# A change to a kernel

A Trainium2 kernel in raw Bass. Each change is traced through the code before it is run; then its result is given, and at the end why.

## The inputs

From the reference program:

~~~python
D_MODEL = 1024
BATCH = 1
SEQ = 256
DEPTH = 2
CHUNK = 64
Q_BLOCK = 128
HEAD_DIM = 64
N_HEADS_TOTAL = D_MODEL // HEAD_DIM
N_HEADS_B = N_HEADS_TOTAL // 4
N_HEADS_A = (N_HEADS_TOTAL - N_HEADS_B) // 2
N_HEADS_C = N_HEADS_TOTAL - N_HEADS_A - N_HEADS_B
DIFF_QK_DIM = HEAD_DIM // 2
DIFF_V_DIM = HEAD_DIM
WIDTH_A = N_HEADS_A * HEAD_DIM
WIDTH_B = N_HEADS_B * DIFF_V_DIM
WIDTH_C = N_HEADS_C * HEAD_DIM
B_QK_WIDTH = N_HEADS_B * 2 * DIFF_QK_DIM
D_MIX = WIDTH_A + WIDTH_B + WIDTH_C
IN_COLS = 3 * WIDTH_A + 2 * B_QK_WIDTH + WIDTH_B + 3 * WIDTH_C
LEFT_CHUNKS = 8
BAND = (LEFT_CHUNKS + 1) * CHUNK
REL_CLIP = 128
D_FF = 2816
NORM_EPS = 1e-6
NEG_INF = -1e30
FFN_RESIDUAL_WEIGHT = 0.5
MEM_LEN = 256
NSA_HEADS = 8
NSA_GROUPS = 2
NSA_HEAD_DIM = 64
CMP_BLOCK = 32
CMP_STRIDE = 16
CMP_HIDDEN = 4 * NSA_HEAD_DIM
SEL_BLOCK = 64
N_SEL = 16
WINDOW = 512
NSA_QBLOCK = 64
FORCE_SCORE = 1e4
GLA_HEADS = 4
GLA_HEAD_DK = 64
GLA_HEAD_DV = 128
GLA_RANK = 16
GLA_TAU = 16.0
def setup_inputs(seed=0):
    out = dict(first_inputs(seed))
    for name, value in second_inputs(seed + 1).items():
        if name != "x":
            out[name + "_2"] = value
    return out
def setup_inputs(seed=0):
    import zlib
    import numpy as np
    out = dict(_drawn_inputs(seed))
    spreads = {}
    factors = {'diff_lambda_q1': 3.687,
     'diff_lambda_k1': 8.0,
     'mem_2': 2.956,
     'ln_mix_2': 8.0,
     'b_merge_2': 8.0,
     'nsa_q_norm_2': 8.0,
     'nsa_k_norm_2': 8.0,
     'cmp_pe_2': 30.772,
     'gla_b_gate_2': 8.0,
     'gla_norm_2': 8.0,
     'mem_norm_2': 8.0,
     'mem_w_kv_2': 2.824,
     'mem_q_norm_2': 8.0,
     'mem_k_norm_2': 8.0,
     'ln_mlp_2': 5.934}
    for name, (base, spread) in spreads.items():
        noise = np.random.default_rng([zlib.crc32(name.encode()), seed]).standard_normal(out[name].shape)
        drawn = base * np.exp(spread * noise) if base else spread * noise
        out[name] = jnp.asarray(drawn.astype(out[name].dtype))
    for name, factor in factors.items():
        out[name] = (out[name] * factor).astype(out[name].dtype)
    return out
~~~

## The kernel

This version passes the check below. Parts that the changes do not touch are left out, as marked.

~~~python
import math
from collections import Counter
from contextlib import ExitStack
from dataclasses import dataclass
from typing import Any
import numpy as np
import concourse.bass as bass
from concourse import mybir
F32 = mybir.dt.float32
F32R = mybir.dt.float32r
I32 = mybir.dt.int32
ALU = mybir.AluOpType
ACT = mybir.ActivationFunctionType
AX = mybir.AxisListType
P = 128
S = 256
MT = S // P
D = 1024
KD = D // P
L = 2
EPS = 1e-6
# ... lines 22 to 29 stand in the diff
COLS1 = 3072
QKV_A, QKV_B, QKV_C = 768 + 1152, 0, 768
OUT_ORDER = (3, 4, 5, 6, 7, 0, 1, 2)
FFN_PIECES = FFN_STRIPS * 6
PIECES1 = 2 * FFN_PIECES + COLS1 // 512 * 4 + KD
MLP_STRIPS = 4096 // 512
N_CMP = 15
PIECES2 = 2 * 4 + 13 * 4 + 12 + KD + MLP_STRIPS * 8
PIECES = L * (PIECES1 + PIECES2)
LEVELS = (128, 64, 32, 16, 8, 4, 2, 1)
SCORE, TURNED, OUT = (4, 5), 6, 7
SEG = ((0, P), (P, S))
BLOCKS = (0, P, 2 * P)
HEAD_COL = {"stick": QKV_C, "band": QKV_A}
NSA_UNITS = 17
Y1_EVENT = {3: 1, 4: 1, 5: 2, 6: 3, 7: 4, 0: 5, 1: 6, 2: 7}
Y2_EVENT = {0: 1, 1: 2, 2: 3, 3: 4, 8: 5, 9: 6, 10: 7, 11: 8, 4: 9, 5: 9, 6: 10, 7: 10}
def mix1_order():
    order, work = [], []
    def between(n=1):
        for _ in range(n):
            if work:
                order.append(work.pop(0))
    diff = [("qk", "diff")] + [("unit", "diff", t) for t in range(10)] + [("diff_norm", i) for i in range(3)]
    stick = [("qk", "stick")] + [("unit", "stick", t) for t in range(8)]
    band = [("qk", "band")] + [("unit", "band", t) for t in range(8)]
    for i in range(COLS1 // 512):
        for j in range(4):
            order.append(("strip", i, j))
            if j < 3:
                between()
        order.append(("take", i))
        work += {0: diff, 3: stick, 5: band}.get(i, [])
        between(min(i, 2))
    made = {3: 1, 4: 1, 5: 2, 6: 3, 7: 4, 0: 5, 1: 6, 2: 7}
    ready = lambda: sum(s in order for s in (("diff_norm", 2),)) + sum(
        ("unit", k, t) in order for k in ("stick", "band") for t in (3, 5, 7))
    for i, kt in enumerate(OUT_ORDER[:-2]):
        while ready() < made[kt]:
            between()
        order.append(("rows", i, kt))
        between()
    between(len(work))
    order.append(("last_rows",))
    return order
STRIPS2 = ("nk", "nq", "z3", "mk", "mq", "mv", "gqk", "gv") + ("merge",) * 6 + ("gr",)
Y2_TILE = {2: 0, 1: 4, 0: 8}
BRANCHES = (2, 0, 1)
ROWS2 = {2: 0, 0: 0, 1: 4}
def mix2_work():
    windows, prep, mem, memory_in, gla, nsa = (
        [(name, i) for i in range(9)] for name in ("windows", "prep", "mem", "memory_in", "gla", "nsa"))
    cmp = [("cmp", k // 4, k % 4) for k in range(8)]
    mu = [("mem_unit", t) for t in range(6)]
    gu = [[("gla_unit", hp, t) for t in range(5)] for hp in range(2)]
    decay = [[("decay", hp, i) for i in range(4)] for hp in range(2)]
    nu = [("nsa_unit", t) for t in range(NSA_UNITS + 2)]
    none = ()
    return {
        "nk": (none, none, none, none),
        "nq": (none, [memory_in[0]], none, [memory_in[1]]),
        "z3": ([prep[0], windows[0]], [memory_in[2]], [prep[1], windows[1]], [prep[2]]),
        "mk": (none, [prep[3]], none, [cmp[0], mem[0]]),
        "mq": ([cmp[1], mem[1]], [cmp[2], mem[2]], [cmp[3], mem[3]], [cmp[4], mem[4]]),
        "mv": ([mem[8], cmp[5], mem[5]], [cmp[6], mem[6]], [cmp[7], ("take_cmp",), mem[7]], [mu[0]]),
        "gqk": ([mu[1], nsa[0]], [mu[2]], [mu[3], nsa[1]], [nsa[6], nsa[2]]),
        "gv": ([mu[4], nsa[3]], [gla[0]], [mu[5], nsa[4]], [gla[1], nsa[5]]),
        ("merge", 0): ([nu[0], gla[2]], [decay[0][0]], [nu[1], decay[0][1]], [decay[0][2]]),
        ("merge", 1): ([nu[2], decay[0][3]], [nu[3]], [gu[0][0]], [nu[4]]),
        ("merge", 2): ([gu[0][1]], [nu[5]], [gu[0][2]], [nu[6]]),
        ("merge", 3): ([gu[0][3]], [nu[7]], [gu[0][4], decay[1][0]], [nu[8], decay[1][1]]),
        ("merge", 4): ([nu[9], decay[1][2]], [nu[10]], [nu[11], decay[1][3]], [nu[12]]),
        ("merge", 5): ([gu[1][0]], [nu[13]], [gu[1][1]], [nu[14]]),
        "gr": ([gu[1][2]], [nu[15]], [gu[1][3]], [nu[16]]),
        ("rows", 2): ([nu[17], gu[1][4]], [nu[18]], [gla[3]], [gla[4]]),
        ("rows", 0): ([gla[5]], [gla[6]], [gla[7]], none),
        ("rows", 1): (none, none),
    }
def mix2_order():
    order, merges, work = [], 0, mix2_work()
    for i, name in enumerate(STRIPS2):
        behind = work[(name, merges) if name == "merge" else name]
        merges += name == "merge"
        for j in range(4):
            order.append(("strip", i, j))
            if j == 3:
                order.append(("take", i))
            order += behind[j]
    for b in BRANCHES:
        for i, steps in enumerate(work["rows", b]):
            order.append(("rows", b, i))
            if b == 2 and i < 3:
                order.append(("gate", BRANCHES[i]))
            if i == 3:
                order += [("branch", b, m) for m in range(MT)]
            order += steps
    order.append(("last_branch",))
    return order
def mix2_pieces():
    steps = [step for step in mix2_order() if step[0] in ("strip", "rows")]
    return {step: i for i, step in enumerate(steps)}
@dataclass
class Memory:
    nc: Any
    T: dict
    raw: Any
    hi: Any
    lo: Any
    x: Any
    h_hi: Any
    h_lo: Any
    y_hi: Any
    y_lo: Any
    big: Any
    memkv: Any
    soft: Any
    qT: Any
    kT: Any
    consts: Any
    special: Any
    extra: Any
    small: Any
    psum: Any
def f32(a):
    return a.bitcast(F32)
def flat(a):
    return a.rearrange("p a b -> p (a b)")
def tiles(a):
    return a.rearrange("p (m c) -> p m c", m=MT)
SEMAPHORES = (
    "hi", "lo", "used",
    "x_in0", "x_in1", "const", "rot", "pre", "par", "mem_in", "masks", "angles", "stored", "w1_0", "w1_1",
    "xt", "xhi", "xlo",
    "ss", "var", "guess", "rstd",
    "silu", "prod", "turned", "yhi", "ylo",
    "f", "fss", "fguess", "x",
    "z0", "z1", "z2", "z3", "z4", "z5",
    "qkt", "qk", "score", "mn", "exp", "prob", "pturn", "pt", "o", "rowtile",
    "lsub", "logw", "w",
    "lamp", "lame", "ob_read", "ob_sq", "ob", "obt", "y1hi", "y1lo",
    "z_nk", "z_mk", "z_mv", "z_nq", "z_mq", "z_gr", "z_z3", "z_gqk", "z_gv", "z_cmp", "z_merge",
    "gains", "mkey", "nsq", "rotated",
    "doubled", "wt", "wsum", "hidden",
    "cpe", "cdve", "cact", "gclip", "gexp",
    "cmin", "cshift", "cexp", "cprob", "cturn", "cpt",
    "glt", "glow", "gate", "gabs", "gsig", "gsum", "diff", "decay", "eb", "gread", "att", "go", "og",
    "gscaled", "gt",
    "y2hi", "y2lo", "sigmoid", "branch", "merged",
    "act", "dve",
)
# ... lines 180 to 190 stand in the diff
        y_hi=sb("y_hi", [P, 12, S], F32R),
        y_lo=sb("y_lo", [P, 12, S], F32R),
        big=sb("big", [P, 12904]),
        memkv=sb("memkv", [P, MT, 1024]),
        soft=sb("soft", [P, 2, 2, 512]),
        qT=sb("qT", [P, 4, S]),
        kT=sb("kT", [P, 4, S]),
        consts=sb("consts", [P, 1024]),
        special=sb("special", [P, 5888]),
        extra=sb("extra", [P, 2048]),
        small=sb("small", [P, 512]),
        psum=stack.enter_context(nc.psum_tensor("psum", [P, 8, 512], F32)),
    )
class Views:
    def __init__(self, M):
        big, special, extra, consts, small = M.big, M.special, M.extra, M.consts, M.small
        at = [0]
        def cell(n):
            at[0] += n
            assert at[0] <= 500, at
            return small[:, at[0] - n:at[0]]
        self.ident = consts[:, 0:128]
        self.tri = consts[:, 128:256]
        self.ones = consts[:, 256:384]
        self.ones2 = consts[:, 256:512]
        self.strict = consts[:, 512:640]
        self.causal = consts[:, 640:896]
        self.cmp_table = consts[:, 896:928].rearrange("p (m n) -> p m n", m=MT)
        self.cmp_valid = consts[:, 928:960].rearrange("p (m n) -> p m n", m=MT)
        self.own_values = consts[:, 960:968]
        self.own_keys = consts[0:32, 968:970]
        self.work_act = tiles(big[:, 0:1024])
        self.work_prod = tiles(big[:, 1024:2048])
        self.work_sq = tiles(big[:, 2048:4096])
        self.work_post = tiles(big[:, 4096:6144])
        self.x_cells = (cell(2), cell(2), cell(2))
        self.scale = self.x_cells[2]
        self.f_cells = (cell(2), cell(2), cell(2), cell(2))
        self.eps = cell(1)
        self.inv_freq = cell(8)
        self.pre1 = special[:, 3328:3376].rearrange("p (l i k) -> p l i k", l=L, i=3)
        self.pre2 = special[:, 5600:5648].rearrange("p (l i k) -> p l i k", l=L, i=3)
        self.pos_i = small[:, 500:503].bitcast(I32)
        self.pos_f = small[:, 504:507]
        self.trig_flat = extra[:, 1872:1920]
        self.trig = self.trig_flat.rearrange("p (f m i) -> p f m i", f=2, m=3)
        self.hid = [extra[:, 512 + 128 * i:640 + 128 * i] for i in range(3)]
        self.stat = [[cell(8) for _ in range(3)] for _ in range(2)]
        self.z1 = tiles(big[:, 0:6144])
        self.post = [big[:, 6144 + 1024 * i:7168 + 1024 * i] for i in range(3)]
        self.band = big[:, 9216:10752].rearrange("p (h k) -> p h k", h=NA)
        self.alibi = special[:, 0:1024].rearrange("p (h k) -> p h k", h=NB)
        self.lam_in = special[:, 1056:1184].rearrange("p (i k) -> p i k", i=4)
        self.lam_c = special[:, 1184:1186]
        self.subln = special[:, 1216:1280]
        self.lam_t = special[:, 1280:1312]
        self.ob = special[:, 1536:2048]
        self.ob2 = special[:, 2048:2560]
        self.lb = [special[:, 2560 + 384 * i:2944 + 384 * i] for i in range(2)]
        self.lams = cell(8)
        self.c_ratio = [cell(2), cell(2)]
        self.r0 = cell(8)
        self.ob_cells = (cell(8), cell(8), cell(8))
        self.masks_flat = special[:, 0:1024]
        self.masks = self.masks_flat.rearrange("p (i q) -> p i q", i=8)
        self.b_merge = special[:, 1024:4096]
        self.gain12 = special[:, 4096:4864]
        self.gla_gain = special[:, 4864:4865]
        self.w2 = special[:, 4992:5248].rearrange("p (k e d) -> p k e d", k=2, e=2)
        self.w_gate = special[0:16, 5248:5504]
        self.pe_rows = special[:, 5504:5536].rearrange("p (k j) -> p k j", k=2)
        self.b_gate = special[:, 5560:5562]
        self.mem_gain = special[:, 5568:5570]
        self.cmp_gain = special[0:32, 5824:5888]
        self.znq = tiles(big[:, 0:2048])
        self.zz = tiles(big[:, 2048:2640])
        self.gqk = tiles(big[:, 2640:3664])
        self.gv = tiles(big[:, 3664:4688])
        self.gr = tiles(big[:, 4688:5712])
        self.mq = tiles(big[:, 5712:6736])
        self.merge = tiles(big[:, 6736:12880])
        self.windows = [big[:, 6736 + 512 * kv:7248 + 512 * kv] for kv in range(2)]
        self.w1 = [[a[:, at:at + 1024] for a, at in places] for places in (
            ((big, 2640), (big, 3664), (big, 4688), (extra, 0)), ((big, 7760), (big, 8784), (big, 10832), (big, 11856)))]
        self.doubled = big[:, 9808:10832]
        self.gla_q = [big[:, 1408 + 256 * i:1664 + 256 * i] for i in range(2)]
        self.gla_k = [M.kT[:, 2 + i, :] for i in range(2)]
        self.gla_z, self.gla_sum = (
            a.rearrange("p (a t) -> p a t", a=2) for a in (big[:, 5712:6224], extra[:, 512:1024]))
        self.decays = [big[:, at:at + 1024].rearrange("p (l t) -> p l t", l=4) for at in (4688, 5712)]
        self.gla_prod = big[:, 0:1024]
        self.att = [big[:, 1024 + 128 * i:1152 + 128 * i] for i in range(2)]
        self.att_off = big[:, 1280:1408]
        self.merged = self.merge[:, :, 2 * D:3 * D]
        self.q_buf = M.memkv[:, :, :].rearrange("p m c -> p (m c)").rearrange("p (l t) -> p l t", l=8)
        self.softf = M.soft[:, :, :, :].rearrange("p a b c -> p (a b c)")
        self.mem_sq, self.head_sq = [flat(M.qT), flat(M.kT)], tiles(self.softf[:, 1024:2048])
        self.vb = extra[:, 0:512]
        self.hid_rows = extra[0:32, 0:512]
        self.hid_rep = extra[:, 896:1152].rearrange("p (e c) -> p e c", e=2)
        self.kb = extra[0:32, 1152:1280]
        self.kbd = extra[:, 1280:1312]
        self.pc = extra[:, 1312:1568]
        self.pct = extra[:, 1568:1824]
        self.gates = extra[:, 1824:1872].rearrange("p (m c) -> p m c", m=MT)
        self.glow = self.pct[0:16, :]
        self.kcn = extra[0:32, 1920:1984]
        self.tmp32 = extra[0:32, 1984:2048]
        self.tmp_v = self.hid[1][:, 0:64]
        self.mn16, self.sum16, self.inv16 = cell(16), cell(16), cell(16)
        self.cells24 = (cell(24), cell(24), cell(24))
        self.cells8 = (cell(8), cell(8), cell(8))
        self.m_cells = (cell(2), cell(2), cell(2))
        self.k_cells = (cell(8), cell(8), cell(8))
        self.c_cells = (cell(1), cell(1), cell(1))
        self.dests = {"nk": self.znq[:, :, 512:1024], "nq": self.znq[:, :, 0:512], "mq": self.mq, "z3": self.zz,
                      "gqk": self.gqk, "gv": self.gv, "mk": M.memkv[:, :, 0:512], "mv": M.memkv[:, :, 512:1024]}
    def qk_jobs(self, kind, M):
        if kind == "diff":
            return [(self.z1, QKV_B + 128 * i, M.qT[:, i, :], -32.0 ** -0.5) for i in range(2)] + [
                (self.z1, QKV_B + 256 + 128 * i, M.kT[:, i, :], 1.0) for i in range(2)]
        if kind in HEAD_COL:
            col, scale = HEAD_COL[kind], -0.125 if kind == "band" else 0.125
            return [(self.z1, col + 128 * i, M.qT[:, i, :], scale) for i in range(3)] + [
                (self.z1, col + 384 + 128 * i, M.kT[:, i, :], 1.0) for i in range(3)]
        if kind == "mem_q":
            return [(self.mq, P * h, M.qT[:, h, :], self.mem_gain[:, 0:1]) for h in range(4)]
        if kind == "mem_k":
            return [(M.memkv, P * h, M.kT[:, h, :], self.mem_gain[:, 1:2]) for h in range(4)]
        if kind == "gla":
            return [(self.gqk, P * i, self.gla_q[i], 0.125) for i in range(2)] + [
                (self.gqk, 256 + P * i, self.gla_k[i], 1.0) for i in range(2)]
        return [(self.znq, 512, M.kT[:, 0, :], 1.0), (self.znq, 640, M.kT[:, 1, :], 1.0)] + [
            (self.znq, P * j, M.qT[:, j, :], -0.125) for j in range(4)]
def sp_program(M, V, sem, landed):
    sp, T = M.nc.sync, M.T
    n = Counter()
    def piece():
        c = n["piece"]
# ... lines 330 to 336 stand in the diff
            piece()
        sp.dma_start(target, source).then_inc(sem[name], 16)
    def first_mixer(layer):
        if layer:
            sp.wait_ge(sem["x"], 12 * layer)
        for i in range(3):
            load(V.post[i], T["post1"][layer, i].partition_broadcast(P))
        load(M.special[:, 0:1024], T["special1"])
        load(V.lam_in, T["lams"][layer].partition_broadcast(P))
        load(V.lam_c, T["lam_const"][layer].partition_broadcast(P))
        load(V.subln, T["subln"][layer].partition_broadcast(P))
        load(V.band, T["band"][layer])
    def second_mixer(layer):
        if layer == 0:
            sp.wait_ge(sem["xlo"], 8 * 3 * L)
            load(V.masks_flat, T["masks"], "masks")
        else:
            sp.wait_ge(sem["x"], 4 * (3 * L + 2 * layer - 1))
        for target, name in ((V.w2, "w2"), (V.w_gate, "w_gate"), (V.pe_rows, "pe"), (V.b_gate, "b_gate")):
            load(target, T[name][layer])
        load(V.gla_gain, T["gla_gain"][layer].rearrange("(p o) -> p o", o=1))
        load(V.mem_gain, T["mem_gain"][layer])
        for target, name in ((V.b_merge, "b_merge"), (V.gain12, "gain12")):
            load(target, T[name][layer].partition_broadcast(P))
        load(V.cmp_gain, T["cmp_gain"][layer].partition_broadcast(32))
        load(M.memkv[:, :, :], T["mem"].rearrange("b (m p) d -> p (b m) d", p=P), "mem_in")
    for layer in range(L):
        for _ in range(8):
            piece()
        first_mixer(layer)
        while n["piece"] < layer * PIECES1 + PIECES1 - FFN_PIECES + 8:
            piece()
        if layer == L - 1:
            second_mixer(0)
        while n["piece"] < (layer + 1) * PIECES1:
            piece()
    for layer in range(L):
        while n["piece"] < L * PIECES1 + layer * PIECES2 + 8:
            piece()
        for kv in range(2):
            for i, target in enumerate(V.w1[kv]):
                piece()
                sp.dma_start(target, T["w1"][layer, kv, i]).then_inc(sem[f"w1_{kv}"], 16)
        while n["piece"] < L * PIECES1 + (layer + 1) * PIECES2 - 8 * MLP_STRIPS + 8:
            piece()
        if layer + 1 < L:
            second_mixer(layer + 1)
        while n["piece"] < L * PIECES1 + (layer + 1) * PIECES2:
            piece()
def in_mixer(c):
    block, at = divmod(c, PIECES1) if c < L * PIECES1 else divmod(c - L * PIECES1, PIECES2)
    if c < L * PIECES1:
        return FFN_PIECES - 4 <= at < PIECES1 - FFN_PIECES + 4 or at >= PIECES1 - 4
    return at < PIECES2 - 8 * MLP_STRIPS + 4 or at >= PIECES2 - 4
def pool_program(M, sem):
    pool = M.nc.gpsimd
    for c in range(PIECES):
        slot = c % RING
        pool.wait_ge(sem["hi"], c + 1)
        parts = 4 if in_mixer(c) else 1
        for i in range(parts):
            w = slice(i * PIECE // parts, (i + 1) * PIECE // parts)
            t = pool.tensor_tensor(M.lo[:, slot, w], M.raw[:, slot, w], f32(M.hi[:, slot, w]), ALU.subtract)
        t.then_inc(sem["lo"], 1)
def pe_program(M, V, sem):
    pe, psum, hi, lo = M.nc.tensor, M.psum, M.hi, M.lo
    h_hi, h_lo, y_hi, y_lo, soft, qT, kT = M.h_hi, M.h_lo, M.y_hi, M.y_lo, M.soft, M.qT, M.kT
    n = Counter()
    free = {0: None, 1: None, "turned": None, "out": None}
    def nxt(name, k=1):
        n[name] += k
        return n[name]
    def wait_free(bank):
        if free[bank]:
            pe.wait_ge(sem[free[bank][0]], free[bank][1])
    def product(out, lhs_hi, lhs_lo, rhs_hi, rhs_lo, start, stop):
        pe.matmul(out, lhs_hi, rhs_hi, start=start, stop=False)
        pe.matmul(out, lhs_hi, rhs_lo, start=False, stop=False)
        return pe.matmul(out, lhs_lo, rhs_hi, start=False, stop=stop)
    def strip_piece(c, j, a_hi, a_lo, bank, feats=None):
        pe.wait_ge(sem["lo"], c + 1)
        slot = c % RING
        if feats is not None:
            pe.wait_ge(sem["xlo"], 8 * feats + 4 + j + 1)
        for i in range(2):
            k = 2 * j + i
            for m in range(MT):
                w = slice(i * 512, i * 512 + 512)
                t = product(psum[:, bank + m, :], a_hi[:, k, m * P:m * P + P], a_lo[:, k, m * P:m * P + P],
                            hi[:, slot, w], lo[:, slot, w], k == 0, k == KD - 1)
        t.then_inc(sem["used"], 1)
    def rows_tile(c, m, kt, a_hi, a_lo, bank, start, stop):
        slot = c % RING
        for i in range(2):
            w = slice(i * 512, i * 512 + 512)
            t = product(psum[:, bank + 2 * m + i, :], a_hi[:, kt, m * P:m * P + P], a_lo[:, kt, m * P:m * P + P],
                        hi[:, slot, w], lo[:, slot, w], start, stop)
        return t
    def rows(c, kt, a_hi, a_lo, bank, start, stop=False):
        pe.wait_ge(sem["lo"], c + 1)
        for m in range(MT):
            t = rows_tile(c, m, kt, a_hi, a_lo, bank, start, stop)
        t.then_inc(sem["used"], 1)
    def last_rows(c, kt, n_kt, a_hi, a_lo, bank):
        for m in range(MT):
            for i in range(n_kt):
                if m == 0:
                    pe.wait_ge(sem["lo"], c + i + 1)
                t = rows_tile(c + i, m, kt + i, a_hi, a_lo, bank, False, i == n_kt - 1)
                if m:
                    t.then_inc(sem["used"], 1)
            if m == 0:
                t.then_inc(sem["f"], 1)
    def turned_tile(src, m, pairs, banks, ready, until):
        f = n["feats"]
        for pair in pairs:
            if ready == "x_in":
                pe.wait_ge(sem[f"x_in{m}"], 16)
            elif ready and pair % 2 == 0:
                pe.wait_ge(sem[ready], until + 2 * m + pair // 2 + 1)
            if m:
                pe.wait_ge(sem["xlo"], 8 * f + pair + 1)
            for i in range(2):
# ... lines 460 to 462 left out
    def enter(src, banks, ready, until, c, tile_piece, pair_of):
        f = n["feats"]
        turned_tile(src, 0, range(4), banks, ready, until)
        for m in range(MT):
            for j in range(4):
                pe.wait_ge(sem["lo"], c + j + 1)
                pe.wait_ge(sem["xlo"], 8 * f + 4 * m + pair_of(j) + 1)
                t = tile_piece(c + j, m, j)
                if m:
                    t.then_inc(sem["used"], 1)
# ... lines 473 to 475 left out
    def strip_tile(c, m, j):
        slot = c % RING
        for i in range(2):
            k, w = 2 * j + i, slice(i * 512, i * 512 + 512)
            t = product(psum[:, m, :], h_hi[:, k, m * P:m * P + P], h_lo[:, k, m * P:m * P + P],
                        hi[:, slot, w], lo[:, slot, w], k == 0, k == KD - 1)
# ... lines 482 to 660 left out
    def mix2(layer, c0):
# ... lines 662 to 832 left out
        for step in mix2_order():
# ... lines 834 to 849 left out
            elif what == "cmp":
                kv, j = step[1:]
                if j == 0:
                    pe.wait_ge(sem["wsum"], 2 * layer + kv + 1)
                    pe.wait_ge(sem[f"w1_{kv}"], 64 * layer + 64)
                if kv == 0 and j == 0:
                    wait_free("out")
                for jj in range(4):
                    k = 4 * j + jj
                    t = pe.matmul(psum[0:32, OUT, kv * 256:kv * 256 + 256], V.windows[kv][:, 32 * k:32 * k + 32],
                                  V.w1[kv][j][:, jj * 256:jj * 256 + 256], start=k == 0, stop=k == 15)
                if kv and j == 3:
# ... lines 862 to 864 left out
            elif what == "windows":
                kv = step[1]
                pe.wait_ge(sem["doubled"], layer + 1)
                pe.wait_ge(sem["xlo"], 8 * n["feats"])
                wait_free(kv)
                for g in range(2):
                    for m in range(MT):
                        col = ((m * 2 + kv) * 2 + g) * 128
                        t = pe.transpose(psum[:, SCORE[kv], g * S + m * P:g * S + m * P + P],
                                         V.doubled[:, col:col + 128], V.ident)
                t.then_inc(sem["wt"], 1)
                free[kv] = ("wsum", nxt("wsum"))
# ... lines 877 to 941 left out
    for layer in range(L):
# ... lines 943 to 948 left out
    for layer in range(L):
# ... lines 950 to 954 left out
def act_program(M, V, sem, landed):
    act, psum, T = M.nc.scalar, M.psum, M.T
# ... lines 957 to 969 left out
    def round_piece(c):
# ... lines 971 to 973 left out
        slot = c % RING
        act.wait_ge(landed[slot], 16 * (c // RING + 1))
        if c >= RING:
            act.wait_ge(sem["used"], c - RING + 1)
        act.activation(M.hi[:, slot, :], M.raw[:, slot, :], ACT.Copy).then_inc(sem["hi"], 1)
# ... lines 979 to 1021 left out
    def last_rows(c, n_kt, bank, norm):
        round_piece(c + AHEAD)
# ... lines 1024 to 1027 left out
        for i in range(1, n_kt):
            round_piece(c + i + AHEAD)
        if norm:
            row_squares(bank, 1, ("used", c + n_kt))
        def between():
            if norm:
                row_guess(1)
            round_piece(c + n_kt + AHEAD)
        return between
    def feed_forward(c, strips, gated, n0, rstd, once=None):
# ... lines 1038 to 1040 left out
        def project(c, s):
            bank = 2 if s == n0 + 1 else 0
            for j in range(4):
                round_piece(c + j + AHEAD)
            act.wait_ge(sem["used"], c + 4)
# ... lines 1046 to 1053 left out
        def turn(c, s):
# ... lines 1055 to 1057 left out
            act.wait_ge(sem["used"], c)
# ... lines 1059 to 1064 left out
        for s in range(n0 + 2, n0 + strips):
            project(c, s)
            turn(c, s - 1)
            for i in range(kts):
                round_piece(c + 4 + i + AHEAD)
# ... lines 1070 to 1073 left out
        for i in range(kts):
            round_piece(c + i + AHEAD)
# ... lines 1076 to 1093 left out
        act.activation(out, src, ACT.Copy, scale=scale).then_inc(sem[name], 1)
# ... lines 1095 to 1098 left out
    def mix1(layer, c0, rstd):
# ... lines 1100 to 1108 left out
        for step in mix1_order():
            what = step[0]
            if what == "strip":
                round_piece(c0 + 4 * step[1] + step[2] + AHEAD)
# ... lines 1113 to 1115 left out
            elif what == "take" and step[1] % 2:
                i = step[1]
                act.wait_ge(sem["used"], c0 + 4 * i + 4)
# ... lines 1119 to 1150 left out
            elif what == "rows":
                round_piece(c0 + 24 + step[1] + AHEAD)
# ... lines 1153 to 1155 left out
    def mix2(layer, c0, rstd):
# ... lines 1157 to 1204 left out
        for step in mix2_order():
            what = step[0]
            if what == "strip":
                round_piece(piece[step] + AHEAD)
# ... lines 1209 to 1218 left out
            elif what == "take":
                i = step[1]
                name = names[i]
                if name in ("mk", "nq", "mq", "gqk"):
                    act.wait_ge(sem["used"], piece["strip", i, 3] + 1)
                    act.wait_ge(sem["rstd"], m_rstd if name == "mk" else rstd)
                    take(V.dests[name], 2 * (i % 2), V.m_cells[2] if name == "mk" else V.scale, "z_" + name)
                elif name == "gr":
                    act.wait_ge(sem["used"], piece["strip", i, 3] + 1)
# ... lines 1228 to 1233 left out
            elif what == "prep" and step[1] == 0:
                act.wait_ge(sem["z_nq"], layer + 1)
                act.wait_ge(sem["z_nk"], layer + 1)
# ... lines 1237 to 1284 left out
            elif what == "rows":
                round_piece(piece[step] + AHEAD)
# ... lines 1287 to 1296 left out
            elif what == "last_branch":
# ... lines 1298 to 1300 left out
                for i in range(KD - 2):
                    round_piece(c + i + AHEAD)
# ... lines 1303 to 1309 left out
    for m in range(MT):
        load(M.x[:, m, :], T["x"].rearrange("b (m p) d -> p (b m) d", p=P)[:, m, :], f"x_in{m}")
    load(M.consts[:, :], T["consts"], "const")
    load(V.pre1, T["pre1"].rearrange("l p i k -> p l i k"), "pre")
    load(V.pre2, T["pre2"].rearrange("l p i k -> p l i k"), "pre")
    for c in range(AHEAD):
# ... lines 1316 to 1318 left out
    c, rest = 0, lambda: round_piece(AHEAD)
    for layer in range(L):
        rstd = x_features(V.pre1[:, layer, 0, :], (2, 3, 4, 5), rest)
        if layer == 0:
            act.wait_ge(sem["dve"], 1)
            for m in range(MT):
                load(V.pos_i[:, m:m + 1],
                     T["positions"].rearrange("b (p o) -> p (b o)", o=1)[m * P:m * P + P, :], "rot")
            ends = T["positions"].rearrange("b (n t) -> (b n) t", t=16)
            for g in range(2):
                load(V.pos_i[16 * g:16 * g + 15, 2:3], ends[1:16, 15:16], "rot", allow_slow_non_contiguous=True)
            load(V.inv_freq, T["consts"][:, 976:984], "rot")
# ... lines 1331 to 1335 left out
    for layer in range(L):
# ... lines 1337 to 1341 left out
    rows_out = T["out"].rearrange("b (m p) d -> p (b m) d", p=P)
# ... lines 1343 to 1346 left out
def dve_program(M, V, sem):
# ... lines 1348 to 1423 left out
    def feed_forward(c, strips, gated, n0, rstd, gain, once=None):
# ... lines 1425 to 1457 left out
        return c, lambda: add_plain(4, 1, ("used", c))
# ... lines 1459 to 1488 left out
    def mix1(layer, c0, rstd):
# ... lines 1490 to 1565 left out
        for step in mix1_order():
            what = step[0]
            if what == "take" and step[1] % 2 == 0:
                i = step[1]
                dve.wait_ge(sem["used"], c0 + 4 * i + 4)
# ... lines 1571 to 1601 left out
    def mix2(layer, c0, rstd):
# ... lines 1603 to 1608 left out
        def windows(i):
            kv = i
            rows_ = V.windows[kv]
# ... lines 1612 to 1614 left out
            for g in range(2):
                ps4 = psum[:, SCORE[kv], g * S:g * S + S].rearrange("p (n j r) -> p r j n", j=8, r=2)
                for par in range(2):
                    for half in range(2):
                        pr = slice(64 * par, 64 * par + 64)
                        t = dve.tensor_tensor(
                            whole[pr, 8 * half:8 * half + 8, g, 0:15], ps4[pr, par, :, half:half + 15],
                            V.pe_rows[pr, kv, 8 * half:8 * half + 8].unsqueeze(2).broadcast_to((64, 8, 15)), ALU.add)
# ... lines 1623 to 1864 left out
        for step in mix2_order():
# ... lines 1866 to 1872 left out
            elif what == "take":
                i = step[1]
                name = names[i]
                if name in ("nk", "mv", "z3", "gv"):
                    dve.wait_ge(sem["used"], piece["strip", i, 3] + 1)
# ... lines 1878 to 1888 left out
                elif name == "merge":
                    cols = slice(512 * merges, 512 * merges + 512)
                    merges += 1
                    dve.wait_ge(sem["used"], piece["strip", i, 3] + 1)
# ... lines 1893 to 1920 left out
            elif what == "branch":
                b, m = step[1:]
                dve.wait_ge(sem["used"], piece["rows", b, 3] + 1)
                branch(b, m)
            elif what == "last_branch":
# ... lines 1926 to 1928 left out
                def second_tile():
                    dve.wait_ge(sem["used"], c)
# ... lines 1931 to 1933 left out
        return c + KD, lambda: add_plain(4, 1, ("used", c + KD))
# ... lines 1935 to 1988 left out
    for layer in range(L):
# ... lines 1990 to 1997 left out
    for layer in range(L):
# ... lines 1999 to 2005 left out
def build(nc, T):
    with ExitStack() as stack:
        M = memory(nc, T, stack)
        V = Views(M)
        sem = {name: stack.enter_context(nc.semaphore("s_" + name)) for name in SEMAPHORES}
        landed = [stack.enter_context(nc.semaphore(f"s_landed{i}")) for i in range(RING)]
# ... lines 2012 to 2016 left out
def pieces_of(w, cols):
    K, N = w.shape
    per = PIECE // cols
    a = w.reshape(K // P // per, per, P, N // cols, cols)
    return a.transpose(3, 0, 2, 1, 4).reshape(-1, P, PIECE)
def ffn_pieces(up, down, strips, rows_per):
    u = up.reshape(strips, 4, P, PIECE)
    d = down.reshape(strips, rows_per, P, PIECE)
# ... lines 2025 to 2095 left out
def kernel(**inputs):
# ... lines 2097 to 2125 left out
    T, feed = {}, {}
    for name, v in arrays.items():
        feed[f"in_{name}"] = np.ascontiguousarray(v)
        T[name] = nc.dram_tensor(f"in_{name}", v.shape, mybir.dt.from_np(v.dtype), kind="ExternalInput").ap()
    T["out"] = nc.dram_tensor("out", (1, S, D), F32, kind="ExternalOutput").ap()
    build(nc, T)
    return run_bass_kernel_spmd(nc, [feed], core_ids=[0]).results[0]["out"]
~~~

## The check

Each version is built for the chip and then run in the instruction-level simulator with its race detector on. The run must end, and the outputs must be finite and agree with the reference within bounds. A version can fail by a data race, a semaphore race, a deadlock, NaN or inf, wrong values, a read of memory that it has not written, or a refusal by the build. The simulator fills memory that was never written with NaN and refuses most reads of bytes that still belong to an earlier tile.

## Change 1, to the kernel above

~~~diff
--- before.py
+++ after.py
@@ -22,8 +22,8 @@
 BIG = 1e30
 HUGE = 3e38
 PIECE = 1024
-RING = 4
-AHEAD = 3
+RING = 6
+AHEAD = 5
 D_FF = 2816
 FFN_STRIPS = D_FF // 256
 NA, NB = 6, 4
@@ -180,11 +180,12 @@
 def memory(nc, T, stack):
     def sb(name, shape, dtype=F32):
         return stack.enter_context(nc.sbuf_tensor(name, list(shape), dtype))
+    with nc.sbuf_tensor("raw", [P, RING, PIECE], F32) as raw:
+        pass
+    lo = sb("lo", [P, RING, PIECE], F32R)
     return Memory(
-        nc=nc, T=T,
-        raw=sb("raw", [P, RING, PIECE]),
+        nc=nc, T=T, raw=raw, lo=lo,
         hi=sb("hi", [P, RING, PIECE], F32R),
-        lo=sb("lo", [P, RING, PIECE], F32R),
         x=sb("x", [P, MT, D]),
         h_hi=sb("h_hi", [P, KD, S], F32R),
         h_lo=sb("h_lo", [P, KD, S], F32R),
@@ -330,7 +331,7 @@
         n["piece"] += 1
         slot = c % RING
         if c >= RING:
-            sp.wait_ge(sem["lo"], c - RING + 1)
+            sp.wait_ge(sem["used"], c - RING + 1)
         sp.dma_start(M.raw[:, slot, :], T["stream"][c]).then_inc(landed[slot], 16)
     def load(target, source, name="par"):
         for _ in range(3):
~~~

### Trace

1. The diff, in order.
 - `RING = 4` to `6` and `AHEAD = 3` to `5`: touches every `c % RING`, the `landed` list (now 6 semaphores), and all `round_piece(... + AHEAD)` calls.
 - `memory`: `raw` is allocated and released, then `lo` is allocated with the same shape. `hi` follows.
 - `piece()` in the SP program: the wait changes from `sem["lo"] >= c - RING + 1` to `sem["used"] >= c - RING + 1`.

2. Space. One ring of [P, 4, 1024] floats is 16 KiB per partition. Before there were three rings, 48 KiB. Now `raw`/`lo` share 24 KiB and `hi` takes 24 KiB, 48 KiB again. If the released range is handed out again, `raw[:, slot, w]` and `lo[:, slot, w]` are the same bytes. If it is not, every access to the ring is still ordered at least as strictly. Two more semaphores stay below the 256 on the core, of which some are reserved; `SEMAPHORES` lists fewer than 150 names.

3. Does the in-place subtraction damage its input? The Pool code writes `M.lo[:, slot, w]` from `M.raw[:, slot, w]` and `hi`. Each element lands on the element it came from, and each Q7 core stays in its own 16 partitions. With `parts` of 4 the columns are disjoint. ACT reads `raw` before its `hi` increment, and Pool waits `hi >= c + 1`. The operands are SBUF only, legal for Pool.

4. Does the DMA of a later piece overwrite `lo` under the PE? Piece 6 goes to slot 0 and waits `used >= 1`. Piece 7 waits `used >= 2`. Piece 100 (slot 4) waits `used >= 95`, that is, piece 94 in slot 4. `strip_piece` and `rows` increment on their last matmul. `enter` and `last_rows` increment only for m = 1, after the last read. TensorE matmuls complete in order, so the count covers all earlier readers. This is the old `hi` guard, and it closes the alias.

5. `landed`: ACT waits `16 * (c // RING + 1)` on the slot's own semaphore. The DMA of c is behind `used >= c - 5`, which lies behind the ACT wait for c - 6. One DMA per slot is in flight, so no increment can stand in for another.

6. Can the new SP wait deadlock against ACT? ACT at piece c rounds c + 5 and waits `used >= c + 5 - 6 + 1 = c`. With the old constants it is c + 3 - 4 + 1 = c. SP's wait for piece c + 5 is `used >= c` too, so SP never withholds a piece that ACT could otherwise have rounded. `enter` holds 4 pieces unreleased, and 6 slots suffice. `last_rows` with two pieces rounds c + 6 at `used >= c + 1`, reached by its first m = 1 increment.

7. SP blocks beside the stream. `PIECES1` is 132 + 24 + 8 = 164. For layer 1, SP issues pieces to 171 and waits `x >= 12`. Piece 171 needs `used >= 166`, which comes after that x. ACT needs no more than about 169 before x, so there is no cycle. `second_mixer(0)` comes after piece 269 and waits `xlo >= 48`. Piece 269 needs `used >= 264`, and the features of that block arrive without SP's help. Its 11 loads end about piece 303, before the mixer at 328.

8. `w1`: let B be the base of a second mixer. SP issues piece B+8 and then `V.w1[0][0]`; after B+11 comes the fourth array, and after B+15 the last of kv = 1. The last needs `used >= B + 10`. PE first waits `w1_0` at `cmp[0]`, which follows strip piece B+15. No deadlock.

9. These eight loads have no wait of their own. Unlike the parameters of `first_mixer(1)` and of both `second_mixer` calls, which have waits on `x` or `xlo`, they are ordered only by the wait in the `piece()` before them. What did the old wait order? Piece B+8 waited `lo >= B + 5`, so Pool had seen `hi >= B + 5`, so ACT had rounded B+4. With `AHEAD = 3` the tail's `between()` rounds B+3, and B+4 is rounded in the mixer at strip piece 1. The DMA was therefore behind everything that ACT does in `x_features`.

10. What does the new wait order? Piece B+8 now waits `used >= B + 3`. PE needed `lo >= B + 3` for that, hence ACT's rounding of B+2. With `AHEAD = 5` ACT rounds up to B+5 by the `rest` callback, and B+2 is rounded during the tail of the previous block. Through the `hi` route, ACT's work in `x_features` is no longer covered.

11. Does another route cover it? `enter` waits `xlo >= 8 * f + 4 * m + pair_of(j) + 1`, for m = 1 `xlo >= 8 * f + 4 + j + 1`. For j = 2 this is pair 2 of tile 1, so x is complete (`pair // 2`), and so are the reads of the gains behind x. It covers ACT's high-part copies of those pairs, but not what ACT does after them. The row statistic `rstd` is needed only at `take`, so PE can run pieces B..B+3 without it.

12. Which bytes? `V.w1[0][0]` is `big[:, 2640:3664]` and the next is 3664:4688. `work_sq` is `big[:, 2048:4096]`, with tile 1 at 3072:4096. If ACT squares x for `ss` into `work_sq` after its last copies for tile 1, that write meets the DMA of `w1[0][0]` with nothing between them. The body of `x_features` is left out, so the place and target of the square are not printed. What is printed is that the edge which ordered them is gone.

13. Of the other `w1` targets, 7760:9808 and 10832:12880 meet `post`, `band` and `merge`, whose readers lie before x. In its block `extra[:, 0:1024]` is first used inside the mixer. `windows` (6736:7760) and `doubled` (9808:10832) are disjoint from them. `first_mixer(1)` and both `second_mixer` calls keep explicit waits.

14. Weighing. The aliased ring, slot reuse, space and progress all close. What stays open is the `w1` load: the deeper `RING`, which lowers the wait before it from `B + 5` to `B + 3`, moves ACT's guaranteed position from inside the mixer to before its feature pass, while the target overlaps the squares' scratch. The forecast is a data race between the `w1[0][0]` DMA and ACT's scratch write in `work_sq`. A pass remains quite possible if the squares come before the tile's copies or go elsewhere.

Verdict before the run: it fails with a data race (chance of passing: 46 in 100).

### Result

The version failed with a data race.

~~~text
RaceCondition: Single-core race (core 0)
WRITE(big) without proper synchronization with prior op WRITE(big) which is Activation instruction #819, but this WRITE is only synchronized with Activation instructions through #816. The current op is SDMA packets on HWDGE queue of SP (qSPDynamicHW) engines 0,1,2,3,4,5,6,7,8,9,10,11,12,13,14,15 (#364 on engine 0).
Prior Instruction I-16209 : ACT Activation wait:S[s_x]>=24 out=[dt.float32@big_set+3072:[[12904, 128], [1, 1024]], dt.float32@small_set+1:[[512, 128], [1, 1]]] in=[dt.float32@x_set+1024:[[2048, 128], [1, 1024]], 0, 1, 0] func=ActivationFunctionType.Square  update:S[s_ss]++1
Current Instruction I-746 :  SP DMACopy out=[dt.float32@big_set+2640:[[12904, 128], [1, 1024]]] in=[dt.float32@in_w1_set:[[1024, 128], [1, 1024]]] queue=qSPDynamicHW mode=Copy oob_is_err=True cce_op=AluOpType.bypass single_packet=False ant_dge_precooked=True  update:S[s_w1_0]+=16
~~~

## Trying a fix

Step 12 found this. ACT's `Square` #819, at `s_x` >= 24, writes `big+3072`, the upper half of `work_sq`; the `w1[0][0]` DMA writes `big+2640`, 1024 columns. SP's `used` wait reaches ACT only through #816, as steps 9 to 11 explain.

~~~diff
--- before.py
+++ after.py
@@ -378,4 +378,5 @@
             for i, target in enumerate(V.w1[kv]):
                 piece()
+                sp.wait_ge(sem["hi"], n["piece"] - 2)
                 sp.dma_start(target, T["w1"][layer, kv, i]).then_inc(sem[f"w1_{kv}"], 16)
         while n["piece"] < L * PIECES1 + (layer + 1) * PIECES2 - 8 * MLP_STRIPS + 8:
~~~

After piece B+8 the count is B+9, so the first load waits `hi >= B+7`. Piece B+6 is rounded at strip piece 1, after the squares, the ACT position the old chain gave; each of the eight loads regains its own. Rounding B+6 needs only `used >= B+1` and an issued piece, so no cycle appears. The ring and its aliasing stay. The remaining risk is an ordering in left-out lines that the old `lo` wait also supplied. Chance of passing: 86 in 100.

The patched version passed the check.

The patch cures the fault: all eight `w1` loads stand again where the old chain put them against ACT. The run confirms this in the checker, not on a chip. Loads past 4096 of `big` may not need their waits. The ring change stays whole, but SP's later pieces queue behind each wait. "needs only `used >= B+1` and an issued piece" is false: ACT must first clear its earlier waits, partly left out.

## Why change 1 failed

A write by an engine and a later DMA write to the same bytes that another engine issues need a semaphore chain between them; the message applies that rule. In the passing kernel the chain ran from SP's `lo` wait through Pool's `hi` wait to an ACT rounding inside the mixer, later in ACT's order than its squares.

A chip can be harmed. The Trainium skill's SBUF page gives DMA and engines separate ports, and its overview page says engines synchronize only through semaphores. A square landing after the load would replace weights that `cmp` reads.

On a chip. Not run.

The trace in hindsight. The forecast was right. Steps 9 to 12 decided it. One phrase is false: step 14 puts ACT's guaranteed position before its feature pass, while the `xlo` wait of step 11 proves ACT part-way through it, past tile 1's copies up to pair 2 but short of the square. The forecast does not depend on that phrase. Step 12 rested on the unprinted body of `x_features`; the message settled that doubt. Step 13's claim that in its block `extra[:, 0:1024]` is first used inside the mixer, and parts of step 7 on progress, also rested on left-out lines. The patched version keeps the aliased ring, `RING = 6` and the `used` wait, so the doubts of steps 2 to 8 close for the checker there.

To carry over. When a ring's reuse wait moves to another semaphore or its depth changes, list the DMAs on the same queue that have no wait of their own. For each, recompute how far every engine is proven to have come, and compare the target with bytes that an engine may still read or write.
